# A change to a kernel

A Trainium2 kernel in raw Bass. Each change is traced through the code before it is run; then its result is given, and at the end why.

## The inputs

From the reference program:

~~~python
D_MODEL = 1024
BATCH = 1
SEQ = 1024
DEPTH = 1
DEC_BATCH = 8
DEC_SEQ = 1
PAST_LEN = 4096
PAGE_SIZE = 128
N_GROUPS = 4
W_GRP = D_MODEL // N_GROUPS
HEAD_DIM = 64
H_A = W_GRP // HEAD_DIM
H_C = W_GRP // HEAD_DIM
H_M = 4
HEAD_DIM_M = W_GRP // H_M
G_B = 4
GB_DIM = W_GRP // G_B
CHUNK = 128
QBLK = 128
C_PAIRS = ((128, 1), (512, 4), (2048, 16))
C_WIN = 2048
N_MEM = 256
N_BUCKETS = 32
MAX_DIST = 2048
CONV_W = 3
D_FF = ((8 * D_MODEL // 3 + 127) // 128) * 128
FORGET_BIAS_MEAN = 2.0
EPS = 1e-6
NEG = -1e30
PROJ_WIDTHS = (W_GRP, W_GRP, W_GRP, H_A, W_GRP, W_GRP, W_GRP, W_GRP, W_GRP, W_GRP)
D_IN = sum(PROJ_WIDTHS)
kernel_name = 'hybrid_fox_sgu_dilated_mem_decoder_step'
_drawn_inputs = setup_inputs
def setup_inputs(seed: int = 0) -> dict:
    key = jax.random.key(seed)
    ks = iter(jax.random.split(key, 40))
    def nrm(shape, scale=1.0):
        return scale * jax.random.normal(next(ks), shape, jnp.float32)
    n_pages = PAST_LEN // PAGE_SIZE
    n_used = DEC_BATCH * n_pages
    n_pool = n_used + (n_used + 3) // 4
    cw = min(C_WIN, PAST_LEN)
    page_table = jax.random.permutation(next(ks), n_pool)[:n_used].reshape(DEC_BATCH, n_pages).astype(jnp.int32)
    return {
        'x_prompt': nrm((BATCH, SEQ, D_MODEL)),
        'x_sample': nrm((DEC_BATCH, DEC_SEQ, D_MODEL)),
        'mem_prompt': nrm((BATCH, N_MEM, D_MODEL)),
        'cache_a_k': nrm((DEPTH, n_pool, PAGE_SIZE, H_A, HEAD_DIM)),
        'cache_a_v': nrm((DEPTH, n_pool, PAGE_SIZE, H_A, HEAD_DIM)),
        'cache_a_logf': jax.nn.log_sigmoid(FORGET_BIAS_MEAN + nrm((DEPTH, n_pool, PAGE_SIZE, H_A))),
        'cache_c_k': nrm((DEPTH, DEC_BATCH, cw, H_C, HEAD_DIM)),
        'cache_c_v': nrm((DEPTH, DEC_BATCH, cw, H_C, HEAD_DIM)),
        'cache_mem_k': nrm((DEPTH, DEC_BATCH, N_MEM, H_M, HEAD_DIM_M)),
        'cache_mem_v': nrm((DEPTH, DEC_BATCH, N_MEM, H_M, HEAD_DIM_M)),
        'state_ffn_conv': nrm((DEPTH, DEC_BATCH, CONV_W - 1, 2 * D_FF)),
        'page_table': page_table,
        'norm_mix': 1.0 + nrm((DEPTH, D_MODEL), 0.02),
        'w_in': nrm((DEPTH, D_MODEL, D_IN), D_MODEL ** -0.5),
        'b_forget': FORGET_BIAS_MEAN + nrm((DEPTH, H_A), 0.5),
        'qk_gain': 1.0 + nrm((DEPTH, 6, HEAD_DIM), 0.02),
        'w_spatial': nrm((DEPTH, G_B, CHUNK, CHUNK), CHUNK ** -0.5),
        'b_spatial': 1.0 + nrm((DEPTH, G_B, CHUNK), 0.1),
        'rel_bias': nrm((N_BUCKETS, H_C), 0.1),
        'norm_mem': 1.0 + nrm((DEPTH, D_MODEL), 0.02),
        'w_mem_kv': nrm((DEPTH, D_MODEL, 2 * W_GRP), D_MODEL ** -0.5),
        'norm_out': 1.0 + nrm((DEPTH, D_MODEL), 0.02),
        'w_out': nrm((DEPTH, D_MODEL, D_MODEL), D_MODEL ** -0.5),
        'norm_ffn': 1.0 + nrm((DEPTH, D_MODEL), 0.02),
        'w_up': nrm((DEPTH, D_MODEL, 2 * D_FF), D_MODEL ** -0.5),
        'conv_w': nrm((DEPTH, CONV_W, 2 * D_FF), CONV_W ** -0.5),
        'conv_b': nrm((DEPTH, 2 * D_FF), 0.02),
        'w_down': nrm((DEPTH, D_FF, D_MODEL), D_FF ** -0.5),
    }
def setup_inputs(seed=0):
    import zlib
    import numpy as np
    out = dict(_drawn_inputs(seed))
    spreads = {}
    factors = {'norm_mix': 2.825,
     'norm_mem': 2.837,
     'norm_out': 3.573,
     'norm_ffn': 2.936,
     'conv_b': 5.106}
    for name, (base, spread) in spreads.items():
        noise = np.random.default_rng([zlib.crc32(name.encode()), seed]).standard_normal(out[name].shape)
        drawn = base * np.exp(spread * noise) if base else spread * noise
        out[name] = jnp.asarray(drawn.astype(out[name].dtype))
    for name, factor in factors.items():
        out[name] = (out[name] * factor).astype(out[name].dtype)
    return out
~~~

## The kernel

This version passes the check below. Parts that the changes do not touch are left out, as marked.

~~~python
import math
import numpy as np
import concourse.bass as bass
from concourse import mybir
from concourse.alu_op_type import AluOpType as ALU
from contextlib import ExitStack
P = 128
DM, SEQ, NSAMP, NMEM = 1024, 1024, 8, 256
COLS = NSAMP + SEQ
KC = DM // P
NT = SEQ // P
WG, HD, NH = 256, 64, 4
DFF = 2816
FT = DFF // P
# ... lines 15 to 19 left out
CH = 344
# ... lines 21 to 71 left out
def build(nc, t):
# ... lines 73 to 77 left out
    with ctx:
# ... lines 79 to 94 left out
        rstd_bc = keep("rstd_bc", [P, COLS])
        epsc = keep("epsc", [P, 1])
# ... lines 97 to 108 left out
        hhi = keep("hhi", [P, KC, COLS], f32r)
        hoff = cur[0] - KC * COLS * 4
        hlo = keep("hlo", [P, KC, COLS], f32r)
# ... lines 112 to 173 left out
        prod8 = at("prod8", [NSAMP, 2, WG], f32, u10_0 + 4096)[0]
        HC = 258
        H2 = 2 * HC
# ... lines 177 to 183 stand in the diff
        wohi0 = at("wohi0", [P, KC, P], f32r, att0)[0]
        def woh(d):
            return wohi0[:, :, :] if d == 0 else wohi[:, d % 2, :, :]
        b11h, o6 = at("b11h", [P, 4, H2], f32r, Q); b11l, o6 = at("b11l", [P, 4, H2], f32r, o6)
        t1h, o6 = at("t1h", [P, 4, H2], f32r, o6); t1l, o6 = at("t1l", [P, 4, H2], f32r, o6)
        b21h, o6 = at("b21h", [P, 4, H2], f32r, o6); b21l, o6 = at("b21l", [P, 4, H2], f32r, o6)
# ... lines 190 to 194 left out
        hlr = at("hlr", [P, KC, COLS], f32, hoff + KC * COLS * 4)[0]
# ... lines 196 to 203 left out
        sqx, o5 = at("sqx", [P, COLS], f32, conv0); sacc, o5 = at("sacc", [P, COLS], f32, o5)
        onesf, o5 = at("onesf", [P, P], f32, o5)
# ... lines 206 to 208 left out
        stT, o5 = at("stT", [P, 2 * FT, 2, NSAMP], f32, set1 + 544)
        assert o5 <= x2off
        p1c, o5 = at("p1c", [P, H2], f32, cfree); u2c, o5 = at("u2c", [P, H2], f32, o5)
# ... lines 212 to 232 left out
        ps = ctx.enter_context(nc.psum_tensor("ps", [P, 8, 512], f32))
# ... lines 234 to 245 left out
        def dram(name, shape):
            return nc.dram_tensor(name, shape, f32, kind="Internal").ap()
        scr_q = dram("scr_q", (3, SEQ, WG))
        scr_b = dram("scr_b", (SEQ, WG))
        scr_qs = dram("scr_qs", (3, NSAMP, WG))
        scr_r = dram("scr_r", (8, NR))
        scr_o = dram("scr_o", (4, NH, NSET, WG))
# ... lines 253 to 258 stand in the diff
                sems[name] = ctx.enter_context(nc.semaphore(name))
            return sems[name]
        units = [(5, 0), (5, 1)] + [(b, tt) for b in range(5) for tt in ["S"] + list(range(NT))]
# ... lines 262 to 267 left out
        bank = {k: (6 if k[1] == "S" else prompt_no[k] % 4) for k in units}
# ... lines 269 to 330 left out
        def load_pages(sp, pool, seq, group, slot, pages=range(4), dst=ring, sem="ring_ld"):
# ... lines 332 to 346 left out
        def cm_load(sp, dst, i, sem, key):
            g, c, b0 = cm[i]
# ... lines 349 to 351 left out
            else:
                src = t["cache_mem_" + key][0, b0:b0 + 4, c * P:(c + 1) * P].rearrange("b r h e -> r b (h e)")
# ... lines 354 to 359 left out
        DORD = [4, 5, 6, 7, 0, 1, 2, 3]
        S3_, S1_, S2_, S4_, A11_, A12_, A22_ = range(7)
        PROD = [("P1", 0)]
        for p in range(FT):
            PROD += [("P5", p), ("P6", p), ("P2", p), ("P7", p)] + ([("P1", p + 1)] if p + 1 < FT else []) \
# ... lines 365 to 371 stand in the diff
            + [((d,), a, b) for d in range(2, KC) for a, b in ((0, 8), (8, 15), (15, FT))]
        NG = len(GRAN)
        g_end = {d: max(n for n in range(NG) if d in GRAN[n][0]) for d in range(KC)}
# ... lines 375 to 399 left out
        NVA = NSAMP * PAGES // 4
# ... lines 401 to 441 left out
        def _(sp):
# ... lines 443 to 451 left out
            def x_load(i):
# ... lines 453 to 456 left out
                sp.dma_start(xslot(i), t["memT"][:, kc, :] if i < 8 else t["xT"][:, kc, c]).then_inc(xsem(i), 16)
# ... lines 458 to 493 left out
            def toe_load(dst, row, sem):
                r = row + 3 if row else 0
                src = scr_r[r:r + 1, 0:SEQ]
                sp.dma_start(dst, bass.AP(src.tensor, src.offset, [[1, P], [1, SEQ]])).then_inc(S(sem), 16)
# ... lines 498 to 566 left out
            for g in range(STEPS):
# ... lines 568 to 591 left out
                if g == 33:
                    sp.wait_ge(S("k_used"), NKA)
                    sp.wait_ge(S("qs_dram"), 48)
                    sp.dma_start(qb[:, :, :], bass.AP(scr_qs.tensor, scr_qs[1].offset, [[0, P], [1, 8 * WG]])).then_inc(S("qb_ld"), 16)
                if g - 1 in CMK_AT and CMK_AT[g - 1] + 4 < NCM:
                    k_load(NKA + 4 + CMK_AT[g - 1])
                if g == 46:
                    sp.wait_ge(S("k_used"), NKA + 6)
                    sp.dma_start(qb[:, :, :], bass.AP(scr_qs.tensor, scr_qs[2].offset, [[0, P], [1, 8 * WG]])).then_inc(S("qb_ld"), 16)
# ... lines 601 to 603 left out
                if g == 44:
                    for d in range(2):
                        sp.dma_start(wost(d)[:, :, :], t["w_outL"][DORD[d]]).then_inc(S(f"wgt_ld{d}"), 16)
# ... lines 607 to 609 left out
            sp.wait_ge(S("acc_cp"), NSET)
            for q in range(4):
# ... lines 612 to 618 stand in the diff
            for h in range(NH):
                c = slice(h * HD, (h + 1) * HD)
# ... lines 621 to 624 left out
            sp.dma_start(wost(2)[:, :, :], t["w_outL"][DORD[2]]).then_inc(S("wgt_ld0"), 16)
            sp.wait_ge(S("wo_split"), 2)
            sp.wait_ge(S("out"), 32)
# ... lines 628 to 639 stand in the diff
            def piece(p, half, q4):
                j = p % 2
# ... lines 642 to 644 left out
            def sums_load(p):
                if p:
                    sp.wait_ge(S("s_raw"), 16 * p)
                sp.dma_start(raw(p, S3_), piece(p, 1, 1)).then_inc(S("s_raw"), 16)
            def plain_load(p):
                if p:
                    sp.wait_ge(S("w_raw"), 48 * p)
                sp.dma_start(raw(p, A11_), piece(p, 0, 1)).then_inc(S("w_raw"), 16)
                sp.dma_start(raw(p, A12_), piece(p, 0, 0)).then_inc(S("w_raw"), 16)
                sp.dma_start(raw(p, A22_), piece(p, 1, 0)).then_inc(S("w_raw"), 16)
            def x2_store(d):
                sp.wait_ge(S("x2_add"), d + 1)
                if d:
                    sp.wait_ge(S("x2_st"), 16 * d)
                sp.dma_start(scr_x2[DORD[d]], x2[:, XP[DORD[d]], :]).then_inc(S("x2_st"), 16)
# ... lines 660 to 673 stand in the diff
                    sp.wait_ge(S("act_st"), 16 * p)
                sp.dma_start(scr_act[p], va[:, :]).then_inc(S("act_st"), 16)
            def down_load(n):
                dd, fa_, fb_ = GRAN[n]
                w = len(dd) * P
                if n >= 2:
                    sp.wait_ge(S("p_done"), NPROD + n - 1)
                src = dnL[fa_:fb_, :, dd[0] * P:dd[0] * P + w].rearrange("f p c -> p f c")
                dst = dnr[n % 2][:, 0:(fb_ - fa_) * w].rearrange("p (f c) -> p f c", c=w)
                sp.dma_start(dst, src).then_inc(S(f"wgt_ld{n % 2}"), 16)
            def act_loads(done, p, fs):
                sp.wait_ge(S("p_done"), p_no[done, p])
                for f in fs:
                    sp.wait_ge(S("act_st"), 16 * (f + 1))
                    if f >= 4:
                        sp.wait_ge(S(f"stage_ld{f % 4}"), 16 * (12 + f // 4))
                    sp.dma_start(fh[f][2], scr_act[f]).then_inc(S(f"stage_ld{f % 4}"), 16)
            for c in range(FT):
                if c + 2 < FT:
                    sp.wait_ge(S("p_done"), p_no["P7", c])
                    sums_load(c + 2)
                if c == 1:
                    sp.wait_ge(S("x2_st"), 16 * KC)
                    down_load(0)
                if c:
                    act_store(c - 1)
                if c + 2 < FT:
                    sp.wait_ge(S("p_done"), p_no["P4", c])
                    plain_load(c + 2)
                if c == FT - 2:
                    act_loads("P1", FT - 1, (0, 1))
                    sp.wait_ge(S("p_done"), p_no["P3", c])
                    down_load(1)
                    act_loads("P3", c, (2, 3))
# ... lines 708 to 714 stand in the diff
            sp.wait_ge(S("aff"), 2 * FT)
# ... lines 716 to 722 stand in the diff
                cs = slice(ch * CH, (ch + 1) * CH)
                sp.dma_start(t["o_yT"][:, KC - 1, cs], yst[:, cs]).then_inc(S("out"), 16)
# ... lines 725 to 745 left out
        def OBANK(x, r):
            b0 = (0, 2, 6, 0, 3, 6, 3, 6, 6)[x]
# ... lines 748 to 754 left out
        def U3(par):
            return ps[:, 3 * par:3 * par + 3, 0:CH]
        def c3(ap):
            return ap.rearrange("p (b c) -> p b c", b=3)
        @block.tensor
        def _(pe):
# ... lines 761 to 955 left out
            def v_sum(k):
# ... lines 957 to 964 left out
                for q in range(4):
                    if k < NVA:
                        e_, v = sA[:, k // 8, 4 * (k % 8) + q, :], vring[:, k % 4, q, :]
                    else:
                        grp, c, b0 = cm[k - NVA]
# ... lines 970 to 1071 left out
            for d in range(2, KC - 1):
                pe.wait_ge(S("wo_split"), d + 1)
                pe.wait_ge(S("x2_add"), d - 1)
                product(d % 2, lambda kc: woh(d)[:, kc, :], lambda kc: wolo[:, d % 2, kc, :],
                        lambda kc: hhi[:, kc, :], lambda kc: hlo[:, kc, :], KC).then_inc(S("out_pe"), 1)
            pe.wait_ge(S("wo_split"), KC)
            pe.wait_ge(S("x2_add"), KC - 2)
            for kc in range(KC):
                for ch in range(3):
                    out = ps[:, 3 + ch, 0:CH]
                    cs = slice(ch * CH, (ch + 1) * CH)
                    pe.matmul(out, wohi[:, 1, kc, :], hhi[:, kc, cs], start=(kc == 0), stop=False)
                    pe.matmul(out, wohi[:, 1, kc, :], hlo[:, kc, cs], start=False, stop=False)
                    m = pe.matmul(out, wolo[:, 1, kc, :], hhi[:, kc, cs], start=False, stop=(kc == KC - 1))
                m.then_inc(S("o_used"), 1)
            def seven(name, p, slot, lhs, rhs, first, before=None):
                for i in range(4):
                    if before:
                        pe.wait_ge(S("mv_lo"), before[i])
                    r_hi, r_lo = rhs(i)
                    for ch in range(2):
                        out = ps[:, 2 * slot + ch, 0:HC]
                        cs = slice(ch * HC, (ch + 1) * HC)
# ... lines 1095 to 1098 left out
                m.then_inc(S("p_done"), 1)
            half1, half2 = slice(0, H2), slice(H2, COLS)
            B11 = lambda i: (b11h[:, i, :], b11l[:, i, :])
            B21 = lambda i: (b21h[:, i, :], b21l[:, i, :])
            T1 = lambda i: (t1h[:, i, :], t1l[:, i, :])
            V = lambda i: (hhi[:, i, half1], hlo[:, i, half1])
            T3 = lambda i: (hhi[:, i, half2], hlo[:, i, half2])
            B22 = lambda i: (hhi[:, 4 + i, half1], hlo[:, 4 + i, half1])
            T4 = lambda i: (hhi[:, 4 + i, half2], hlo[:, 4 + i, half2])
            def p1(p):
                pe.wait_ge(S("st_lo"), 3 * p + 1)
# ... lines 1110 to 1136 stand in the diff
                    p1(p + 1)
                pe.wait_ge(S("copied"), 3 * p + 3)
                seven("P4", p, slotX[p], A22_, T4, False, (12, 14, 16, 21) if f0 else None)
                pe.wait_ge(S("c_sum"), 5 * p + 2)
                seven("P3", p, slotY[p], S4_, B22, False)
            def down(n, d, f, chs, first, last):
# ... lines 1143 to 1147 left out
                for ch in chs:
                    out, cs = ps[:, 3 * (d % 2) + ch, 0:CH], slice(ch * CH, (ch + 1) * CH)
# ... lines 1150 to 1153 left out
            pe.wait_ge(S("c_sum"), 5 * (FT - 1) + 1)
            for n, (dd, fa_, fb_) in enumerate(GRAN):
                pe.wait_ge(S("st_lo"), 3 * FT + n + 1)
                if dd[0] >= 2 and fa_ == 0:
                    pe.wait_ge(S("x2_add"), KC + dd[0] - 1)
                if n < NG - 1:
                    for f in range(fa_, fb_):
                        if n < 5:
                            pe.wait_ge(S("mv_lo"), 21 + f + 1)
                        for d in dd:
                            if n == 0 and f == 0 and d == 1:
                                pe.wait_ge(S("c_sum"), 5 * (FT - 1) + 4)
                            m = down(n, d, f, range(3), f == 0, f == FT - 1)
                    m.then_inc(S("p_done"), 1)
                else:
                    for ch in range(3):
                        for f in range(fa_, fb_):
                            m = down(n, KC - 1, f, (ch,), False, f == FT - 1)
                        m.then_inc(S("p_done"), 1)
        @block.scalar
        def _(act):
# ... lines 1175 to 1180 left out
            def x_hi(i):
# ... lines 1182 to 1185 left out
                act.activation(hhi[:, kc, c], xslot(i), ACT.Copy, scale=gain[:, g, kc:kc + 1]).then_inc(S("x_hi"), 1)
# ... lines 1187 to 1228 left out
            for u, k in enumerate(units):
# ... lines 1230 to 1263 left out
                if k == (1, NT - 1):
# ... lines 1265 to 1267 left out
                    act.activation(fb[:, :], fb[:, :], ACT.Ln, bias=1.0).then_inc(S("fb_act"), 1)
                if k == (2, 4):
                    act.wait_ge(S("csum_pe"), 2)
                    act.activation(crow[:, 0, :], ps[0:32, 7, 64:64 + P], ACT.Copy).then_inc(S("crow"), 1)
                    act.activation(crow[:, 2, :], ones[0:32, :], ACT.Copy, scale=0.0).then_inc(S("crow"), 1)
# ... lines 1273 to 1276 left out
            def hi(H, piece):
                T_.wait("p_tp", PN[(H, piece)])
                i, p = int(piece[1]), H % 2
                if not two(H):
                    for a in range(2):
                        r0 = a * HD
                        if piece[0] == "q":
                            m = act.activation((q1c if i else qhl)[0:HD, p, a * 512:(a + 1) * 512], ps[r0:r0 + HD, 3, 0:512], ACT.Copy,
                                               scale=gcol(H, r0))
# ... lines 1286 to 1347 left out
            def turn_hi(x):
                r = NSAMP if XT[x] == "S" else P
                act.wait_ge(S("ot_pe"), x + 1)
                act.activation(ocols(hhi, x), OBANK(x, r), ACT.Copy).then_inc(S("o_hi"), 1)
# ... lines 1352 to 1408 left out
            o_square_sample(3)
            for x in range(6, 9):
                turn_hi(x)
# ... lines 1412 to 1418 stand in the diff
                if d < KC - 1:
                    act.wait_ge(S("x2_st"), 16 * (d + 1))
                src = x2[:, XP[kc], :]
                act.activation(hgl[:, 0:COLS] if d == KC - 1 else src, src, ACT.Copy, scale=gain[:, 3, kc:kc + 1])\
                    .then_inc(S("hg"), 1)
            def x_high(dst, src):
                act.activation(dst, src, ACT.Copy).then_inc(S("mv_hi"), 1)
            def w_high(p, a, b):
                act.activation(uph[p % 2][:, a:b, :], upr[p % 2][:, a:b, :], ACT.Copy).then_inc(S("st_hi"), 1)
            def w_plain(p):
                act.wait_ge(S("w_raw"), 48 * (p + 1))
                w_high(p, A11_, A22_ + 1)
            def w_sums(p):
                act.wait_ge(S("s_sum"), 2 * (p + 1))
                w_high(p, S3_, S1_ + 1)
            def w_vec(p):
                act.wait_ge(S("s_vec"), 2 * p + 2)
                w_high(p, S2_, S4_ + 1)
            half1, half2 = slice(0, H2), slice(H2, COLS)
            TOP = [x2[:, XP[4 + i], :] for i in range(4)]
            BOT = [x2[:, XP[i], :] for i in range(3)] + [hgl[:, 0:COLS]]
            T4S = [t4b[i][:, :] for i in range(3)] + [hgl[:, COLS:COLS + H2]]
            for d in range(1, KC):
                if 2 <= d <= 5:
                    i = d - 2
                    act.wait_ge(S("hg"), i + 1)
                    x_high(b11h[:, i, :], TOP[i][:, half1])
                    act.wait_ge(S("t_sum"), i + 1)
                    x_high(t1h[:, i, :], t1r[:, i, :])
                square_x2(d - 1)
# ... lines 1449 to 1457 stand in the diff
                act.wait_ge(S("t_sum"), 4 + 3 * i + 2)
                x_high(hhi[:, i, :], TOP[i])
            for i in range(3):
                act.wait_ge(S("o_used"), 5 + i)
                act.wait_ge(S("t_sum"), 4 + 3 * i + 3)
                x_high(hhi[:, 4 + i, half2], T4S[i])
# ... lines 1464 to 1497 stand in the diff
            def affine(dst, u, ft):
                act.activation(dst[:, NSAMP:COLS], u[:, NSAMP:COLS], ACT.Identity, scale=conv[:, 2, ft:ft + 1],
                               bias=conv[:, 3, ft:ft + 1]).then_inc(S("aff"), 1)
            def affine_g(p):
                act.wait_ge(S("c_sum"), 5 * p + 3)
                if p:
                    act.wait_ge(S("gated"), p)
                tails(ug, FT + p)
                affine(vg, ug, FT + p)
            def affine_a(p):
                act.wait_ge(S("c_sum"), 5 * p + 5)
                if p:
                    act.wait_ge(S("act_st"), 16 * p)
                tails(ua, p)
                affine(va, ua, p)
# ... lines 1513 to 1521 stand in the diff
            def down_hi(n):
                dd, fa_, fb_ = GRAN[n]
                w = (fb_ - fa_) * len(dd) * P
                act.wait_ge(S(f"wgt_ld{n % 2}"), 16 * (4 + n // 2 + 1))
# ... lines 1526 to 1549 stand in the diff
                    copy_out(p1c[:, :], slotX[c + 1])
                else:
                    act_hi(2)
                    act_hi(3)
                affine_g(c)
            down_hi(1)
            act_hi(4)
            affine_a(FT - 1)
            act_hi(5)
            silu(FT - 1)
            for f in (6, 7, 8, 9):
                act_hi(f)
# ... lines 1562 to 1570 left out
        def _(dve):
            chain = [0]
            def link(ins):
                chain[0] += 1
                ins.then_inc(S("dve_chain"), 1)
                dve.wait_ge(S("dve_chain"), chain[0])
            dve.memset(ssx[:, :], 1.0).then_inc(S("dve_set"), 1)
            dve.memset(fa[:, :], 0.0).then_inc(S("dve_set"), 1)
            dve.memset(epsc[:, :], EPS).then_inc(S("dve_set"), 1)
# ... lines 1580 to 1582 left out
            def tables():
# ... lines 1584 to 1586 left out
                for j in range(3):
                    w = min(512, NR - 512 * j)
                    dve.wait_ge(S("rt_pe"), (1, 2, 6)[j])
                    dve.tensor_tensor(rtab[:, 512 * j:512 * j + w], ps[0:NH, (2, 3, 5)[j], 0:w], rtab[:, 512 * j:512 * j + w],
                                      ALU.add).then_inc(S("rtab"), 1)
# ... lines 1592 to 1648 left out
            def reduce_sq(k):
# ... lines 1650 to 1654 left out
                dve.tensor_reduce(out=ssn[0:r, i % 2, 0:nh], in_=sq[0:r, i % 2, 0:nh * HD].rearrange("p (h e) -> p h e", e=HD),
                                  axis=AX.X, op=ALU.add).then_inc(S("ss_dve"), 1)
# ... lines 1657 to 1681 left out
            def forget(k):
# ... lines 1683 to 1689 left out
                dve.scalar_tensor_tensor(out=out, in0=zview(k)[:, WG:WG + NH], scalar=rsx[0:r, xi(k):xi(k) + 1],
                                         in1=pv("bf", r), op0=ALU.mult, op1=ALU.add).then_inc(S("dve_z"), 1)
# ... lines 1692 to 1901 left out
            def out(g):
# ... lines 1903 to 1905 left out
                if two(g // NT):
                    dve.reciprocal(rc[:, g % 2, 0:1], ps[:, 6, HD:HD + 1]).then_inc(S("dve_chain"), 1)
# ... lines 1908 to 1911 left out
                else:
                    z = ps[:, 6, 0:2 * (HD + 1)].rearrange("p (a e) -> p a e", a=2)
                    dve.reciprocal(rc[:, g % 2, :].unsqueeze(2), z[:, :, HD:HD + 1]).then_inc(S("dve_chain"), 1)
# ... lines 1915 to 1918 left out
            def cm_dot(i):
                grp, c, b0 = cm[i]
# ... lines 1921 to 1960 left out
                link(dve.tensor_tensor(by_head(prod8[:, 1, :]), by_head(prod8[:, 1, :]), bc(pv("b0", 8)), ALU.add))
# ... lines 1962 to 1985 left out
            def turn_lo(x):
                r = NSAMP if XT[x] == "S" else P
                dve.wait_ge(S("o_hi"), x + 1)
                dve.tensor_tensor(ocols(hlo, x), OBANK(x, r), ocols(hhi, x).bitcast(f32), ALU.subtract).then_inc(S("o_lo"), 1)
# ... lines 1990 to 2080 left out
                return ps[:, 2 * s:2 * s + 2, 0:HC]
            def add_x(d):
                if d == KC - 1:
# ... lines 2084 to 2090 stand in the diff
                        m = dve.tensor_tensor(e[:, cs], ps[:, 3 * d + ch, 0:cs.stop - cs.start], e[:, cs], ALU.add)
                else:
                    m = dve.tensor_tensor(c3(e), U3(d % 2), c3(e), ALU.add)
                m.then_inc(S("x2_add"), 1)
# ... lines 2095 to 2104 stand in the diff
            T4S = [t4b[i][:, :] for i in range(3)] + [hgl[:, COLS:COLS + H2]]
            lows = [0]
            def x_low(dst, src, hi_):
                lows[0] += 1
                dve.wait_ge(S("mv_hi"), lows[0])
                dve.tensor_tensor(dst, src, hi_.bitcast(f32), ALU.subtract).then_inc(S("mv_lo"), 1)
            def top_sum(i):
                dve.wait_ge(S("hg"), i + 1)
                dve.tensor_tensor(t1r[:, i, :], TOP[i][:, half1], TOP[i][:, half2], ALU.subtract).then_inc(S("t_sum"), 1)
            def top_low(i):
                x_low(b11l[:, i, :], TOP[i][:, half1], b11h[:, i, :])
                x_low(t1l[:, i, :], t1r[:, i, :], t1h[:, i, :])
            def bottom(i):
                dve.wait_ge(S("hg"), 5 + i)
                dve.tensor_tensor(TOP[i][:, half2], BOT[i][:, half2], TOP[i][:, half2], ALU.subtract).then_inc(S("t_sum"), 1)
                dve.wait_ge(S("t_sum"), 4 + 3 * i + 1)
                dve.tensor_tensor(TOP[i][:, half1], TOP[i][:, half1], TOP[i][:, half2], ALU.add).then_inc(S("t_sum"), 1)
                dve.wait_ge(S("t_sum"), 4 + 3 * i + 2)
                dve.tensor_tensor(T4S[i], TOP[i][:, half1], BOT[i][:, half1], ALU.subtract).then_inc(S("t_sum"), 1)
            def w_vector(p):
                raw = lambda s: upr[p % 2][:, s, :]
                dve.wait_ge(S("s_sum"), 2 * (p + 1))
                dve.wait_ge(S("w_raw"), 48 * (p + 1))
                dve.scalar_tensor_tensor(out=raw(S2_), in0=raw(S1_), scalar=-1.0, in1=raw(A11_), op0=ALU.mult,
                                         op1=ALU.subtract).then_inc(S("s_vec"), 1)
                dve.wait_ge(S("s_vec"), 2 * p + 1)
                dve.tensor_tensor(raw(S4_), raw(A12_), raw(S2_), ALU.subtract).then_inc(S("s_vec"), 1)
            def w_low(p, n, a, b):
                dve.wait_ge(S("st_hi"), 3 * p + n)
                dve.wait_ge(S("s_vec"), 2 * p + 2)
                dve.tensor_tensor(upl[p % 2][:, a:b, :], upr[p % 2][:, a:b, :], uph[p % 2][:, a:b, :].bitcast(f32), ALU.subtract).then_inc(S("st_lo"), 1)
            def bt(a):
# ... lines 2137 to 2143 stand in the diff
                link(dve.tensor_tensor(sbase[:, :, :], sbase[:, :, :], bt(conv[:, 3, :]), ALU.add))
# ... lines 2145 to 2199 stand in the diff
                dve.wait_ge(S("p_done"), p_no["P4", p])
                dve.scalar_tensor_tensor(out=c2(ug[:, half1]), in0=slot2(slotX[p]), scalar=-1.0, in1=c2(rstd_bc[:, half1]),
                                         op0=ALU.mult, op1=ALU.mult).then_inc(S("c_sum"), 1)
            def c12(p):
                dve.wait_ge(S("p_done"), p_no["P3", p])
                dve.wait_ge(S("copied"), 3 * p + 2)
                dve.tensor_tensor(c2(ua[:, half2]), slot2(slotY[p]), c2(u2c[:, :]), ALU.add).then_inc(S("c_sum"), 1)
                dve.wait_ge(S("c_sum"), 5 * p + 4)
                dve.tensor_tensor(ua[:, :], ua[:, :], rstd_bc[:, :], ALU.mult).then_inc(S("c_sum"), 1)
            def sample(p, u, v, ft, n):
                dve.scalar_tensor_tensor(out=v[:, 0:NSAMP], in0=u[:, 0:NSAMP], scalar=conv[:, 2, ft:ft + 1],
                                         in1=sbase[:, ft, :], op0=ALU.mult, op1=ALU.add).then_inc(S("tap"), 1)
            def taps(p, u, v, ft, n):
                dve.wait_ge(S("aff"), 2 * p + n)
                dve.scalar_tensor_tensor(out=v[:, NSAMP + 1:COLS], in0=u[:, NSAMP:COLS - 1], scalar=conv[:, 1, ft:ft + 1],
                                         in1=v[:, NSAMP + 1:COLS], op0=ALU.mult, op1=ALU.add).then_inc(S("tap"), 1)
                dve.wait_ge(S("tap"), 6 * p + 1 + 2 * n)
                dve.scalar_tensor_tensor(out=v[:, NSAMP + 2:COLS], in0=u[:, NSAMP:COLS - 2], scalar=conv[:, 0, ft:ft + 1],
                                         in1=v[:, NSAMP + 2:COLS], op0=ALU.mult, op1=ALU.add).then_inc(S("tap"), 1)
# ... lines 2219 to 2229 left out
            def sample_a(p):
                dve.wait_ge(S("c_sum"), 5 * p + 5)
# ... lines 2232 to 2234 left out
            def sample_g(p):
                dve.wait_ge(S("c_sum"), 5 * p + 3)
                sample(p, ug, vg, FT + p, 1)
            for c in range(FT):
                more = c + 1 < FT
# ... lines 2240 to 2242 left out
                if more:
                    w_vector(c + 1)
                else:
                    down_low(0)
                if c:
                    taps(c - 1, ug, vg, FT + c - 1, 1)
                if more:
                    w_low(c + 1, 1, A11_, A22_ + 1)
                else:
                    act_low(0)
                if c:
                    taps(c - 1, ua, va, c - 1, 2)
# ... lines 2255 to 2270 stand in the diff
            sample_a(FT - 1)
            down_low(1)
            taps(FT - 1, ug, vg, 2 * FT - 1, 1)
# ... lines 2274 to 2285 left out
            def add_y(d):
                dve.wait_ge(S("p_done"), NPROD + g_end[d] + 1)
                dve.wait_ge(S("y_ld"), 16 * (d + 1))
                dve.tensor_tensor(c3(yst[:, :]), U3(d % 2), c3(yst[:, :]), ALU.add).then_inc(S("x2_add"), 1)
# ... lines 2290 to 2294 left out
            for ch in range(3):
                dve.wait_ge(S("p_done"), NPROD + NG + ch)
# ... lines 2297 to 2299 left out
                dve.tensor_tensor(yst[:, cs], ps[:, 3 + ch, 0:CH], yst[:, cs], ALU.add).then_inc(S("x2_add"), 1)
        @block.gpsimd
        def _(pool):
            pool.memset(nhalf[:, :], -0.5).then_inc(S("pool_chain"), 1)
            chain = [1]
            def inverse_rms(out, src, width, done, value):
                r = src.shape[0]
                n = src.shape[1]
                pool.tensor_scalar(out, src, 1.0 / width, EPS, ALU.mult, ALU.add).then_inc(S("pool_chain"), 1)
# ... lines 2309 to 2311 left out
            def x_add(i):
# ... lines 2313 to 2319 left out
                pool.tensor_tensor(sacx[:, c], sacx[:, c], (sqt0 if i % 2 else sqt1)[:, 0:w], ALU.add).then_inc(S("x_acc"), 1)
# ... lines 2321 to 2375 left out
            pool.wait_ge(S("o_sq"), 36)
            inverse_rms(rso[0:8, 32:36], sso[0:8, 32:36], WG, "rs_o", 4)
            def add_sums(p):
# ... lines 2379 to 2384 stand in the diff
            for p in range(FT):
                add_sums(p)
            for d in range(KC):
                if d:
                    pool.wait_ge(S("x2_add"), KC + d)
                    pool.dma_start(t["o_yT"][:, d - 1, :], yst[:, :]).then_inc(S("y_out"), 16)
                    pool.wait_ge(S("y_out"), 16 * d)
                else:
                    pool.wait_ge(S("x2_st"), 16 * KC)
# ... lines 2394 to 2451 left out
~~~

## The check

Each version is built for the chip and then run in the instruction-level simulator with its race detector on. The run must end, and the outputs must be finite and agree with the reference within bounds. A version can fail by a data race, a semaphore race, a deadlock, NaN or inf, wrong values, a read of memory that it has not written, or a refusal by the build. The simulator fills memory that was never written with NaN and refuses most reads of bytes that still belong to an earlier tile.

## Change 1, to the kernel above

~~~diff
--- before.py
+++ after.py
@@ -177,7 +177,7 @@
         Q = R
         x2off = end - KC * COLS * 4
         x2 = at("x2", [P, KC, COLS], f32, x2off)[0]
-        XP = {0: 0, 4: 1, 1: 2, 5: 3, 2: 4, 6: 5, 3: 6, 7: 7}
+        XP = {0: 0, 3: 1, 4: 2, 1: 3, 5: 4, 6: 5, 2: 6, 7: 7}
         mx = rstd_bc[0:32, 760:761]
         mxb = rstd_bc[0:32, 768:768 + P]
         wohi, o5 = at("wohi", [P, 2, KC, P], f32r, att0 + 256); wolo, o5 = at("wolo", [P, 2, KC, P], f32r, o5)
@@ -253,6 +253,7 @@
         scr_c = dram("scr_c", (8, 2, SEQ))
         scr_x2 = dram("scr_x2", (KC, P, COLS))
         scr_act = dram("scr_act", (FT, P, COLS))
+        scr_rs = dram("scr_rs", (COLS,))
         sems = {}
         def S(name):
             if name not in sems:
@@ -365,7 +366,7 @@
                 + [("P4", p), ("P3", p)]
         p_no = {x: n + 1 for n, x in enumerate(PROD)}
         NPROD = len(PROD)
-        slotX, slotY, slotW, slotF = [0], [1], [2], [3]
+        slotX, slotY, slotW, slotF = [0], [3], [2], [1]
         for p in range(FT):
             slotX.append(slotF[p]); slotY.append(slotW[p]); slotW.append(slotX[p]); slotF.append(slotY[p])
         GRAN = [((0, 1), f, f + 4) for f in (0, 4, 8, 12)] + [((d,), 16, FT) for d in (0, 1)] \
@@ -612,7 +613,7 @@
                 sp.dma_start(scr_o[q], mkd[32 * q:32 * q + NH, :, :]).then_inc(S("acc_st"), 16)
             sp.wait_ge(S("k_used"), NKA + NCM)
             for i in range(3):
-                sp.dma_start(x2[:, XP[DORD[i]], :], t["xT"][:, DORD[i], :]).then_inc(S("x2_ld"), 16)
+                sp.dma_start(x2[:, XP[DORD[i]], :], t["xT"][:, DORD[i], :]).then_inc(S("pre_ld"), 16)
             sp.wait_ge(S("acc_st"), 64)
             sp.wait_ge(S("esum"), 3)
             sp.wait_ge(S("s_nm"), 4 * NT)
@@ -628,12 +629,12 @@
             sp.wait_ge(S("qs_dram"), 48)
             sp.dma_start(wost(3)[:, :, :], t["w_outL"][DORD[3]]).then_inc(S("wgt_ld1"), 16)
             for kc in (7, 1, 2, 3):
-                sp.dma_start(x2[:, XP[kc], :], t["xT"][:, kc, :]).then_inc(S("x2_ldb"), 16)
+                sp.dma_start(x2[:, XP[kc], :], t["xT"][:, kc, :]).then_inc(S("mid_ld"), 16)
             sp.wait_ge(S("oS"), 4)
-            sp.dma_start(stT[:, :, :, :], t["stT"]).then_inc(S("x2_ldb"), 16)
+            sp.dma_start(stT[:, :, :, :], t["stT"]).then_inc(S("mid_ld"), 16)
             sp.wait_ge(S("o_scaled"), 9)
             sp.wait_ge(S("ot_pe"), 9)
-            sp.dma_start(x2[:, XP[0], :], t["xT"][:, 0, :]).then_inc(S("x2_ldb"), 16)
+            sp.dma_start(x2[:, XP[0], :], t["xT"][:, 0, :]).then_inc(S("mid_ld"), 16)
             sp.wait_ge(S("s_pv"), STEPS)
             sp.wait_ge(S("o_sq"), 36)
             upL, dnL = t["w_upL"], t["w_down"]
@@ -660,14 +661,19 @@
             sums_load(0)
             plain_load(0)
             for d in range(KC):
+                if d == KC - 1:
+                    sp.wait_ge(S("mv_lo"), 11)
+                    sums_load(1)
+                    plain_load(1)
                 x2_store(d)
                 if 4 <= d + 3 < KC:
                     sp.wait_ge(S("wo_split"), d + 2)
                     sp.dma_start(wost(d + 3)[:, :, :], t["w_outL"][DORD[d + 3]]).then_inc(S(f"wgt_ld{(d + 3) % 2}"), 16)
-                if d == KC - 2:
-                    sp.wait_ge(S("mv_lo"), 18)
-                    sums_load(1)
-                    plain_load(1)
+            sp.wait_ge(S("stat"), KC + 1)
+            sp.dma_start(scr_rs[0:KC * P].rearrange("(p c) -> p c", p=P), rstd_bc[:, 0:KC]).then_inc(S("pre_ld"), 16)
+            sp.dma_start(scr_rs[KC * P:COLS].rearrange("(p c) -> p c", c=1), rstd_bc[P - NSAMP:P, KC:KC + 1]).then_inc(S("pre_ld"), 16)
+            sp.wait_ge(S("pre_ld"), 80)
+            sp.dma_start(rstd_bc[:, :], bass.AP(scr_rs.tensor, scr_rs.offset, [[0, P], [1, COLS]])).then_inc(S("mid_ld"), 16)
             def act_store(p):
                 sp.wait_ge(S("gated"), p + 1)
                 if p:
@@ -708,7 +714,9 @@
                     act_loads("P5", FT - 1, (4, 5))
             act_loads("P2", FT - 1, (6, 7))
             act_loads("P7", FT - 1, (8, 9, 10, 11))
-            act_loads("P3", FT - 1, range(12, 19))
+            act_loads("P3", FT - 1, range(12, 17))
+            down_load(2)
+            act_loads("P3", FT - 1, (17, 18))
             act_store(FT - 1)
             sp.wait_ge(S("act_st"), 16 * FT)
             act_loads("P3", FT - 1, (19, 20))
@@ -716,7 +724,7 @@
             sp.dma_start(t["o_u10"], u10[:, :, :]).then_inc(S("out"), 16)
             sp.wait_ge(S("out"), 48)
             act_loads("P3", FT - 1, (21,))
-            for n in range(2, NG):
+            for n in range(3, NG):
                 down_load(n)
             for ch in range(3):
                 sp.wait_ge(S("x2_add"), 2 * KC + ch)
@@ -1110,27 +1118,29 @@
                 if p == 0:
                     pe.wait_ge(S("x2_add"), 7)
                 else:
-                    pe.wait_ge(S("c_sum"), 5 * (p - 2) + 4) if p >= 2 else pe.wait_ge(S("ms_cp"), 3)
+                    pe.wait_ge(S("c_sum"), 5 * (p - 2) + 4) if p >= 2 else pe.wait_ge(S("ms_cp"), 1)
                 seven("P1", p, slotX[p], A11_, B11, True, (7,) * 4 if p == 0 else None)
             p1(0)
             for p in range(FT):
                 f0 = p == 0
                 pe.wait_ge(S("st_lo"), 3 * p + 2)
-                pe.wait_ge(S("c_sum"), 5 * (p - 1) + 1) if p else pe.wait_ge(S("x2_add"), 8)
+                if p:
+                    pe.wait_ge(S("c_sum"), 5 * (p - 1) + 1)
                 seven("P5", p, slotY[p], S1_, T1, True, (8,) * 4 if f0 else None)
                 pe.wait_ge(S("st_lo"), 3 * p + 3)
                 pe.wait_ge(S("copied"), 3 * p + 1)
                 seven("P6", p, slotX[p], S2_, V, False, (9, 10, 11, 19) if f0 else None)
-                if f0:
-                    pe.wait_ge(S("sacc"), KC)
-                    pe.matmul(ps[:, 6, 0:NSAMP], onesf[:, :], sacc[:, 0:NSAMP], start=True, stop=True)
-                    pe.matmul(ps[:, 7, :], onesf[:, :], sacc[:, 520:COLS], start=True, stop=True).then_inc(S("ms_pe"), 1)
                 if p:
                     pe.wait_ge(S("c_sum"), 5 * (p - 1) + 3)
+                else:
+                    pe.wait_ge(S("x2_add"), KC)
                 seven("P2", p, slotW[p], A12_, B21, True, (18, 18, 18, 20) if f0 else None)
                 if f0:
-                    pe.wait_ge(S("ms_cp"), 1)
-                    pe.matmul(ps[:, 6, :], onesf[:, :], sacc[:, NSAMP:520], start=True, stop=True).then_inc(S("ms_pe"), 1)
+                    pe.wait_ge(S("stat"), KC)
+                    for c in range(KC + 1):
+                        a = slice(c, c + KC * (P - 1) + 1, KC) if c < KC else slice(COLS - P, COLS)
+                        m = pe.matmul(ps[:, 2, c:c + 1], sacc[:, a], onesf[:, 0:1], start=True, stop=True)
+                    m.then_inc(S("ms_pe"), 1)
                 pe.wait_ge(S("copied"), 3 * p + 2)
                 seven("P7", p, slotX[p], S3_, T3, False)
                 if p + 1 < FT:
@@ -1412,7 +1422,7 @@
             def square_x2(d):
                 act.wait_ge(S("x2_add"), d + 1)
                 if d >= 1:
-                    act.wait_ge(S("sacc"), d)
+                    act.wait_ge(S("stat"), d)
                 act.activation(sqx[:, :], x2[:, XP[DORD[d]], :], ACT.Square).then_inc(S("sqx"), 1)
             def scale_x2(d):
                 kc = DORD[d]
@@ -1449,9 +1459,10 @@
                 if d + 1 < KC:
                     w_out_hi(d + 1)
                 scale_x2(d - 1)
-                if d == 6:
+                if d == 3:
                     w_plain(0)
                     w_sums(0)
+                if d == 4:
                     w_vec(0)
             for i in range(3):
                 act.wait_ge(S("o_used"), i + 1)
@@ -1464,34 +1475,40 @@
                 act.wait_ge(S("hg"), 5 + i)
                 x_high(hhi[:, 4 + i, half1], BOT[i][:, half2])
             act.wait_ge(S("o_used"), KC)
-            x_high(b21h[:, 0:3, :], x2[:, 0:6:2, half1])
+            x_high(b21h[:, 0:3, :], x2[:, 0:7:3, half1])
             act.wait_ge(S("x2_add"), KC)
             scale_x2(KC - 1)
             square_x2(KC - 1)
-            act.wait_ge(S("t_sum"), 15)
-            x_high(hhi[:, 3, :], TOP[3])
-            act.wait_ge(S("p_done"), p_no["P1", 0])
-            act.wait_ge(S("mv_lo"), 14)
             def copy_out(dst, slot):
                 act.activation(dst.rearrange("p (b c) -> p b c", b=2), ps[:, 2 * slot:2 * slot + 2, 0:HC], ACT.Copy)\
                     .then_inc(S("copied"), 1)
-            copy_out(p1c[:, :], slotX[0])
-            act.wait_ge(S("hg"), KC)
-            x_high(b21h[:, 3, :], BOT[3][:, half1])
             def u2_copy(c):
                 act.wait_ge(S("p_done"), p_no["P6", c])
                 if c:
                     act.wait_ge(S("c_sum"), 5 * (c - 1) + 4)
                 copy_out(u2c[:, :], slotX[c])
-            u2_copy(0)
-            act.wait_ge(S("ms_pe"), 1)
-            act.wait_ge(S("mv_lo"), 16)
-            act.activation(rstd_bc[:, 0:NSAMP], ps[:, 6, 0:NSAMP], ACT.Sqrt, scale=1.0 / DM, bias=epsc[:, 0:1]).then_inc(S("ms_cp"), 1)
-            act.activation(rstd_bc[:, 520:COLS], ps[:, 7, :], ACT.Sqrt, scale=1.0 / DM, bias=epsc[:, 0:1]).then_inc(S("ms_cp"), 1)
+            def u3_copy(c):
+                act.wait_ge(S("p_done"), p_no["P7", c])
+                copy_out(ug[:, half2], slotX[c])
+            act.wait_ge(S("p_done"), p_no["P1", 0])
+            act.wait_ge(S("mv_lo"), 14)
+            copy_out(p1c[:, :], slotX[0])
+            act.wait_ge(S("t_sum"), 15)
+            x_high(hhi[:, 3, :], TOP[3])
+            act.wait_ge(S("hg"), KC)
+            x_high(b21h[:, 3, :], BOT[3][:, half1])
             act.wait_ge(S("t_sum"), 16)
             x_high(hhi[:, 7, :], hgl[:, H2:H2 + COLS])
-            act.wait_ge(S("ms_pe"), 2)
-            act.activation(rstd_bc[:, NSAMP:520], ps[:, 6, :], ACT.Sqrt, scale=1.0 / DM, bias=epsc[:, 0:1]).then_inc(S("ms_cp"), 1)
+            act.wait_ge(S("mv_lo"), 18)
+            act.wait_ge(S("x2_st"), 16 * KC)
+            act.wait_ge(S("sqx"), KC)
+            w_plain(1)
+            u2_copy(0)
+            w_sums(1)
+            act.wait_ge(S("ms_pe"), 1)
+            act.activation(rstd_bc[:, 0:KC + 1], ps[:, 2, 0:KC + 1], ACT.Sqrt, scale=1.0 / DM, bias=epsc[:, 0:1]).then_inc(S("ms_cp"), 1)
+            u3_copy(0)
+            w_vec(1)
             def tails(u, ft):
                 act.activation(u10[:, ft, 0:2].unsqueeze(1), u[:, COLS - 2:COLS].unsqueeze(1), ACT.Copy)
                 act.activation(u10[:, ft, 2:10].unsqueeze(1), u[:, 0:NSAMP].unsqueeze(1), ACT.Copy)
@@ -1513,9 +1530,6 @@
             def silu(p):
                 act.wait_ge(S("tap"), 6 * p + 4)
                 act.activation(vg[:, :], vg[:, :], ACT.Silu).then_inc(S("silu"), 1)
-            def u3_copy(c):
-                act.wait_ge(S("p_done"), p_no["P7", c])
-                copy_out(ug[:, half2], slotX[c])
             def act_hi(f):
                 act.wait_ge(S(f"stage_ld{f % 4}"), 16 * (12 + f // 4 + 1))
                 x_high(fh[f][0], fh[f][2])
@@ -1526,24 +1540,22 @@
                 act.activation(dnh[n % 2][:, 0:w], dnr[n % 2][:, 0:w], ACT.Copy).then_inc(S("st_hi"), 1)
             for c in range(FT):
                 more = c + 1 < FT
-                if more:
-                    w_plain(c + 1)
-                else:
-                    down_hi(0)
-                    act_hi(0)
                 if c:
+                    if more:
+                        w_plain(c + 1)
+                    else:
+                        down_hi(0)
+                        act_hi(0)
                     affine_a(c - 1)
-                if more:
-                    w_sums(c + 1)
-                else:
-                    act_hi(1)
-                if c:
+                    if more:
+                        w_sums(c + 1)
+                    else:
+                        act_hi(1)
                     u2_copy(c)
-                if more:
-                    w_vec(c + 1)
-                if c:
+                    if more:
+                        w_vec(c + 1)
                     silu(c - 1)
-                u3_copy(c)
+                    u3_copy(c)
                 if more:
                     act.wait_ge(S("p_done"), p_no["P1", c + 1])
                     act.wait_ge(S("c_sum"), 5 * c + 1)
@@ -2084,7 +2096,7 @@
                     dve.wait_ge(S("o_used"), KC)
                 else:
                     dve.wait_ge(S("out_pe"), d + 1)
-                dve.wait_ge(S("x2_ld"), 48) if d < 3 else dve.wait_ge(S("x2_ldb"), 96)
+                dve.wait_ge(S("pre_ld"), 48) if d < 3 else dve.wait_ge(S("mid_ld"), 96)
                 e = x2[:, XP[DORD[d]], :]
                 if d < 2:
                     for ch, cs in enumerate(OPART):
@@ -2095,10 +2107,10 @@
             def add_sq(d):
                 dve.wait_ge(S("sqx"), d + 1)
                 if d == 0:
-                    dve.tensor_copy(sacc[:, :], sqx[:, :]).then_inc(S("sacc"), 1)
-                else:
-                    dve.wait_ge(S("sacc"), d)
-                    dve.tensor_tensor(sacc[:, :], sacc[:, :], sqx[:, :], ALU.add).then_inc(S("sacc"), 1)
+                    dve.tensor_copy(sacc[:, :], sqx[:, :]).then_inc(S("stat"), 1)
+                else:
+                    dve.wait_ge(S("stat"), d)
+                    dve.tensor_tensor(sacc[:, :], sacc[:, :], sqx[:, :], ALU.add).then_inc(S("stat"), 1)
             half1, half2 = slice(0, H2), slice(H2, COLS)
             TOP = [x2[:, XP[4 + i], :] for i in range(4)]
             BOT = [x2[:, XP[i], :] for i in range(3)] + [hgl[:, 0:COLS]]
@@ -2137,7 +2149,7 @@
                 return a.unsqueeze(2).broadcast_to([P, 2 * FT, NSAMP])
             def sample_base():
                 tmp = u10[:, :, 10:18]
-                dve.wait_ge(S("x2_ldb"), 96)
+                dve.wait_ge(S("mid_ld"), 96)
                 link(dve.tensor_tensor(sbase[:, :, :], stT[:, :, 0, :], bt(conv[:, 0, :]), ALU.mult))
                 link(dve.tensor_tensor(tmp, stT[:, :, 1, :], bt(conv[:, 1, :]), ALU.mult))
                 link(dve.tensor_tensor(sbase[:, :, :], sbase[:, :, :], tmp, ALU.add))
@@ -2145,55 +2157,64 @@
                 link(dve.tensor_copy(u10[:, :, 10:18], stT[:, :, 1, :]))
             dve.wait_ge(S("out"), 32)
             dve.memset(onesf[:, :], 1.0)
-            for d in range(KC):
+            def bottom_low(i):
+                x_low(hlo[:, 4 + i, half2], T4S[i], hhi[:, 4 + i, half2])
+                x_low(hlo[:, 4 + i, half1], BOT[i][:, half2], hhi[:, 4 + i, half1])
+            for d in range(KC - 1):
                 if d + 2 < KC:
                     w_out(d + 2)
-                if d < KC - 1:
-                    add_x(d)
-                if d >= 1:
+                add_x(d)
+                if 1 <= d <= 5:
                     add_sq(d - 1)
                 if 1 <= d <= 4:
                     top_sum(d - 1)
+                if d == 3:
+                    w_low(0, 1, A11_, A22_ + 1)
+                if d == 4:
+                    w_low(0, 3, S2_, S4_ + 1)
                 if d + 2 < KC:
                     w_out_lo(d + 2)
                 if 2 <= d <= 5:
                     top_low(d - 2)
+                if d == 2:
+                    w_vector(0)
+                if d == 3:
+                    w_low(0, 2, S3_, S1_ + 1)
+                if d == 4:
+                    bottom(0)
                 if d == 5:
-                    w_vector(0)
-                    bottom(0)
-                if d == 6:
                     bottom(1)
-                    w_low(0, 1, A11_, A22_ + 1)
-                    w_low(0, 2, S3_, S1_ + 1)
-                    w_low(0, 3, S2_, S4_ + 1)
+                    add_sq(5)
                     sample_base()
+            add_sq(6)
             bottom(2)
             for i in range(3):
                 x_low(hlo[:, i, :], TOP[i], hhi[:, i, :])
-            for i in range(3):
-                x_low(hlo[:, 4 + i, half2], T4S[i], hhi[:, 4 + i, half2])
-                x_low(hlo[:, 4 + i, half1], BOT[i][:, half2], hhi[:, 4 + i, half1])
+            bottom_low(0)
+            bottom_low(1)
             add_x(KC - 1)
-            x_low(b21l[:, 0:3, :], x2[:, 0:6:2, half1], b21h[:, 0:3, :])
+            bottom_low(2)
             bottom(3)
+            x_low(b21l[:, 0:3, :], x2[:, 0:7:3, half1], b21h[:, 0:3, :])
             x_low(hlo[:, 3, :], TOP[3], hhi[:, 3, :])
             add_sq(KC - 1)
             x_low(b21l[:, 3, :], BOT[3][:, half1], b21h[:, 3, :])
             x_low(hlo[:, 7, :], hgl[:, H2:H2 + COLS], hhi[:, 7, :])
-            dve.wait_ge(S("ms_cp"), 3)
-            link(dve.reciprocal(rstd_bc[:, :], rstd_bc[:, :]))
             def c11(p):
                 dve.wait_ge(S("p_done"), p_no["P2", p])
                 dve.wait_ge(S("copied"), 3 * p + 1)
                 if p == 0:
-                    dve.wait_ge(S("ms_pe"), 2)
+                    dve.wait_ge(S("ms_pe"), 1)
                 else:
                     dve.wait_ge(S("tap"), 6 * p)
                 dve.tensor_tensor(c2(ua[:, half1]), slot2(slotW[p]), c2(p1c[:, :]), ALU.add).then_inc(S("c_sum"), 1)
             def c22(p):
                 dve.wait_ge(S("copied"), 3 * p + 3)
                 dve.tensor_tensor(c2(ug[:, half2]), slot2(slotY[p]), c2(ug[:, half2]), ALU.add).then_inc(S("c_sum"), 1)
+            def c22_scale(p):
                 dve.wait_ge(S("c_sum"), 5 * p + 2)
+                if p == 0:
+                    dve.wait_ge(S("mid_ld"), 112)
                 dve.scalar_tensor_tensor(out=ug[:, half2], in0=ug[:, half2], scalar=-1.0, in1=rstd_bc[:, half2],
                                          op0=ALU.mult, op1=ALU.mult)
             def c21(p):
@@ -2255,16 +2276,23 @@
                 c11(c)
                 if c:
                     gated(c - 1)
+                else:
+                    dve.wait_ge(S("ms_cp"), 1)
+                    dve.reciprocal(rstd_bc[:, 0:KC + 1], rstd_bc[:, 0:KC + 1]).then_inc(S("stat"), 1)
                 if more:
                     w_low(c + 1, 2, S3_, S1_ + 1)
                 else:
                     act_low(1)
                 c22(c)
+                if c:
+                    c22_scale(c)
                 if more:
                     w_low(c + 1, 3, S2_, S4_ + 1)
                 else:
                     act_low(2)
                     act_low(3)
+                if c == 0:
+                    c22_scale(c)
                 c21(c)
                 sample_g(c)
             c12(FT - 1)
@@ -2379,6 +2407,8 @@
                 raw = upr[p % 2]
                 pool.wait_ge(S("s_raw"), 16 * (p + 1))
                 pool.wait_ge(S("w_raw"), 48 * (p + 1))
+                if p == 1:
+                    pool.wait_ge(S("mv_lo"), 18)
                 pool.tensor_tensor(raw[:, S1_, :], raw[:, S3_, :], raw[:, A22_, :], ALU.add).then_inc(S("s_sum"), 1)
                 pool.wait_ge(S("s_sum"), 2 * p + 1)
                 pool.tensor_tensor(raw[:, S3_, :], raw[:, S3_, :], raw[:, A11_, :], ALU.add).then_inc(S("s_sum"), 1)
~~~

### Trace

1. The hunks in diff order.
 - `XP` is permuted. `scr_rs` is a new DRAM row.
 - The slot seeds become X=0, Y=3, W=2, F=1. A slot s is banks 2s and 2s+1.
 - `x2_ld` becomes `pre_ld`, and `x2_ldb` becomes `mid_ld`.
 - SP: the loads for p=1, before `x2_store(7)` as they were, now wait `mv_lo` 11 instead of 18, a bounce of `rstd_bc` through `scr_rs` is added, and `down_load(2)` is earlier.
 - PE: the `x2_add` 8 wait moves from P5 to P2, nine one-column matmuls go into bank 2, and `ms_cp` 3 becomes 1.
 - ACT: `sacc` becomes `stat`, the high parts for p=0 move to d=3 and d=4, the slice becomes `0:7:3`, the copies are reordered, and the weights for p=1 are hoisted out of the loop.
 - DVE: add_x semaphore names change, add_sq, w_low, bottom and sample_base are re-timed, the full-width reciprocal becomes nine columns, and `c22_scale` is split off.
 - Pool: `add_sums(1)` waits `mv_lo` 18.

2. Does the new `XP` keep the strided read right? BOT 0, 1, 2 are kc 0, 1, 2, now at slots 0, 3, 6. `x2[:, 0:7:3, half1]` gives 0, 3, 6 in both the high and the low part. The early loads now go to slots 2, 4, 5 (kc 4, 5, 6). What lay under those slots before is in left-out lines.

3. Renamed counters. `pre_ld` has three increments, 48, then two from the bounce, 80. `add_x` for d<3 waits 48, and the bounce starts only after `stat` 9, which DVE raises far later. `mid_ld` has 4+1+1 increments, 96, then 112. The 96 waits (`add_x`, `sample_base`) come on DVE before the reciprocal that gates the 112. No foreign increment can meet them among the printed lines.

4. Do the `mv_hi` and `mv_lo` numbers still match? DVE: top_low gives 1-8, hlo 0-2 gives 9-11, the three `bottom_low` calls 12-17, b21l 18, hlo 3 is 19, b21l 3 is 20, hlo 7 is 21. ACT's x_high order is the same: 1-8, 9-11, 12-17, 18, then hhi 3, b21h 3, hhi 7. The PE tuples (9, 10, 11, 19), (18, 18, 18, 20) and (12, 14, 16, 21) hold.

5. Can the out-projection loop lock up?
 - DVE d=2: `w_vector(0)` needs `s_sum` 2 and `w_raw` 48, from Pool and from loads issued before the stores.
 - DVE d=3: `w_low(0,1)` needs `st_hi` 1, from ACT d=3. That iteration needs `x2_add` 3, `stat` 2 and `t_sum` 2, all given by DVE d=2 before `w_out_lo(4)`.
 - DVE d=4: `w_low(0,3)` needs `st_hi` 3 from ACT d=4. `bottom(0)` needs `hg` 5 from ACT d=5, which needs `x2_add` 5 and `stat` 4, both given earlier in DVE d=4.
 - DVE d=5: `bottom(1)` needs `hg` 6, from ACT d=6 with `stat` 5 present.
 - After the loop: `add_sq(6)` needs `sqx` 7, with `stat` 6 already present.
 Every wait is fed. `st_lo` rises in the order plain, sums, vec.

6. SP at d=7 waits `mv_lo` 11 before `x2_store(7)`. Reaching 11 needs `bottom(2)`, hence `hg` 7, hence `x2_st` 112, whose store was issued at d=6. So it does not block. At 11, TOP 0 to 2 have had their last reads. Whether `upr[1]` lies only over those slots is in left-out lines. Pool's new `mv_lo` 18 covers the S1 write.

7. The statistic. For c<8 the slice is c, c+8, ..., c+1016, which is 128 columns. For c=8 it is 904..1031, so columns 1024..1031 land on partitions 120..127, and `rstd_bc[P - NSAMP:P, KC:KC + 1]` reads those. Each `start=True` clears only bits; the Trainium skill's PSUM page says data stay, and nothing here accumulates. The operands are fp32 in SBUF and the output is in PSUM, which is legal. The order is `stat` 8, matmuls, `ms_pe` 1, Sqrt, `ms_cp` 1, reciprocal, `stat` 9, two stores, `pre_ld` 80, broadcast load, `mid_ld` 112, `c22_scale(0)`. The view `(p c)` puts column 8p+c at partition p, column c, which matches.

8. First-trip banks. P1(0) uses banks 0-1 behind `x2_add` 7. P5(0) uses banks 6-7, outside the projection's 0-5. P2(0) uses banks 4-5 and now waits `x2_add` 8. The statistic in bank 2 comes after that, and P1(1) in banks 2-3 waits `ms_cp` 1. The start of the rotation is guarded.

9. ACT before the loop: `copied` is 1 (p1c), 2 (u2), 3 (u3), and `st_hi` reaches 4, 5, 6 for p=1. `w_plain(1)` needs `w_raw` 96 and `x2_st` 128, neither dependent on P6. DVE at c=0 asks for `st_hi` 4, `copied` 1, `ms_cp` 1, `st_hi` 5, `copied` 3, `st_hi` 6 in turn, and ACT's order serves them.

10. `down_load(2)` waits `p_done` NPROD+1, the end of granule 0. That granule uses act tiles 0 to 3 and `c_sum` up to 5·21+4. None of these needs the later `act_loads` or `act_store(21)`. No cycle.

11. Last-trip banks. The rotation is X'=F, Y'=W, W'=X, F'=Y, so (X,Y,W,F) runs:
 - p=0: (0,3,2,1)
 - p=1: (1,2,0,3)
 - p=2: (3,0,1,2)
 - p=3: (2,1,3,0)
 - p=4: (0,3,2,1)
 The period is 4, and p=21 equals p=1: X=1 (banks 2, 3), Y=2 (banks 4, 5), W=0 (banks 0, 1), F=3. With the old seeds (0,1,2,3), p=1 gives X=3, Y=2, W=0, F=1. There bank 2 belonged to the idle F.

12. Do the down matmuls still have their banks free? `out` is `ps[:, 3 * (d % 2) + ch, 0:CH]`, so d=0 writes banks 0, 1, 2. Its guards are `c_sum` 5·21+1 = 106, `st_lo` 67 and `mv_lo` 22. The 106 is c11(21), which frees W, banks 0-1. Bank 2 is now half of `slotX[21]`. P4(21) accumulates there, and c21(21) reads `slot2(slotX[p])`, giving `c_sum` 108. The only 109 wait is on `d == 1`.

13. Does anything else order c21(21) before that write? P3(21) waits `c_sum` 5p+2 = 107, which is c22. `mv_lo` 22 is `act_low(0)`, before c11 on DVE. `st_lo` 67 is `down_low(0)`, earlier still. On DVE, c22(21) is followed by `c22_scale`, `act_low(2)`, `act_low(3)` and only then c21. So PE can finish P3, write banks 0 and 1, and start bank 2 with f=0 while c21's read of bank 2 is still to come or running. The PSUM page says engines need a guard per bank × quadrant. Five lines of `down` are left out; the printed waits on this path do not reach 108.

14. Weighing. The counters, the statistic, the bounce and the early loads close on the printed lines. The new slot seeds leave the down projection's first write to bank 2 unordered with the read of P4(21) by c21(21); the old seeds had an idle slot there. Every schedule has this missing edge, and the run should end without a lock-up. The forecast is a data race on PSUM bank 2, with spoiled u values as the consequence if unchecked.

Verdict before the run: it fails with a data race (chance of passing: 7 in 100).

### Result

The version failed with a data race.

~~~text
PsumBankConflict: PSUM bank conflict (core 0): PE WRITE(ps) and the earlier DVE READ(ps) both use PSUM bank 2, partitions 0-31, and nothing orders them: the earlier instruction is DVE instruction #1326 and engine PE is only synchronized with DVE instructions through #1322.
Prior Instruction I-21181 : DVE TensorScalarPtr wait:S[p_done]>=153 out=[dt.float32@ug_142_set:[[1032, 128], [1, 516]]] in=[dt.float32@ps_set+1024:[[4096, 128], [512, 2], [1, 258]], -1, dt.float32@rstd_bc_51_set:[[1032, 128], [1, 516]]] op0=AluOpType.mult reverse0=False op1=AluOpType.mult reverse1=False apply_transpose=False is_tensor_scalar_addr=False is_scalar_tensor_tensor=True is_tensor_tensor_scan=False negate_second_output=False  update:S[c_sum]++1
Current Instruction I-13072 :  PE Matmult out=[dt.float32@ps_set+1024:[[4096, 128], [1, 344]]] in=[dt.float32r@fh0_159_set+688:[[1032, 128], [1, 344]], dt.float32r@dnh0_201_set:[[1024, 128], [1, 128]]] start_tensor_calc=True stop_tensor_calc=False tile_size=(128, 128) tile_position=(0, 0) 
~~~

## Trying a fix

Step 13 found it. DVE #1326, waiting p_done 153 and reading slots at ps+1024, is c21(21); the PE write of 344 columns there is d=0, ch=1+1. PE knows DVE only through #1322, c_sum 106 or later. The opening wait must cover 108.

~~~diff
--- before.py
+++ after.py
@@ -1162,5 +1162,5 @@
                     m = pe.matmul(out, lo_, a_hi[:, cs], start=False, stop=last)
                 return m
-            pe.wait_ge(S("c_sum"), 5 * (FT - 1) + 1)
+            pe.wait_ge(S("c_sum"), 5 * (FT - 1) + 3)
             for n, (dd, fa_, fb_) in enumerate(GRAN):
                 pe.wait_ge(S("st_lo"), 3 * FT + n + 1)
~~~

Count 108 is raised by c21(21), so banks 0, 1 and 2 are all free before d=0 writes them; d=1 still waits 109 for banks 4 and 5. No new cycle: c21(21) needs only P4 and earlier work, and granule 0 already needed 109. The increment to 109 follows sample_g's wait for 108 on DVE. What remains is a second fault hidden in the retimed start, the bounce or left-out layouts. Chance of passing: 86 in 100.

The patched version passed the check.

The run confirms that raising the opening wait to 108 cures the race, in the simulator and not on a chip. It keeps the new seeds but gives up an overlap: banks 0 and 1 need only 106, so a wait before ch=2 would do, and "must cover 108" is too strong. The "earlier work" before `c21(21)` on DVE includes `act_low(2)` and `act_low(3)`; the loads and high parts that they need do not wait for the down matmuls. No run tested other hunks alone.

## Why change 1 failed

The rule is on the Trainium skill's PSUM page: guard PSUM by bank × quadrant between engines. Before the change, the seeds left slot 1 idle at p=21, so 106 sufficed for d=0. By that page, an overlap on a chip raises `PSUM_COLLISION` with wrong reads; a write landing first would overwrite P4's sum. Chip timing: not run.

The trace in hindsight. The forecast was right. Steps 11 to 13 decided it: slots run by hand to p=21, then PE's waits compared with `c_sum` 108. Recounted, 106, 107, 108, 109, `st_lo` 67 and `mv_lo` 22 all hold, and so does the period of 4. One detail in step 13 is false: not five but nine lines are left out in `down`, 1143 to 1147 and 1150 to 1153. The conclusion does not depend on that count. Step 13 rested partly on these lines; the message settles that they add no tie that covers the read. Steps 2 and 6 left open what shares memory with the moved x2 slots and `upr[1]`; the patched version keeps those edits and passes, which settles them for the simulator only.

To carry over. When the starting slots of a rotating PSUM assignment change, run the rotation to its last trip and check, for each bank that the next phase writes, that the last access to that bank by another engine is ordered before the write, by a wait of the writer or by a chain of waits through other engines.
